# A change to a kernel

A Trainium2 kernel in Tile. Each change is traced through the code before it is run; then its result is given, and at the end why.

## The inputs

From the reference program:

~~~python
D_MODEL = 1024
BATCH = 1
SEQ = 512
DEPTH = 2
GRID_W = 64
CTX_LEN = 256
N_MIXERS = 3
EPS = 1e-6
N_HEADS = 16
N_KV_HEADS = 4
HEAD_DIM = D_MODEL // N_HEADS
Q_PER_KV = N_HEADS // N_KV_HEADS
QKV_DIM = (N_HEADS + 2 * N_KV_HEADS) * HEAD_DIM
ROPE_THETA = 10000.0
Q_BLOCK = 128
POOL_WINDOWS = (2, 4, 8, 16)
POOL_GROUP = D_MODEL // len(POOL_WINDOWS)
SSM_D_INNER = 2 * D_MODEL
SSM_HEAD_DIM = 64
SSM_HEADS = SSM_D_INNER // SSM_HEAD_DIM
SSM_GROUPS = 4
SSM_HPG = SSM_HEADS // SSM_GROUPS
SSM_STATE = 128
SSM_CONV = 4
SSM_CHUNK = 128
SSM_GN = SSM_GROUPS * SSM_STATE
SSM_CONV_DIM = SSM_D_INNER + 2 * SSM_GN
SSM_IN_DIM = SSM_D_INNER + SSM_CONV_DIM + 2 * SSM_HEADS
DT_MIN = 0.001
DT_MAX = 0.1
MOE_GROUPS = 4
MOE_EXPERTS_PER_GROUP = 8
MOE_EXPERTS = MOE_GROUPS * MOE_EXPERTS_PER_GROUP
MOE_TOPK = 2
MOE_HIDDEN = 512
MOE_BLOCK = 256
N_ATTN_LAYERS = (DEPTH + 2) // N_MIXERS
N_POOL_LAYERS = (DEPTH + 1) // N_MIXERS
N_SSM_LAYERS = DEPTH // N_MIXERS
~~~

The reference program's inputs, by name, type and shape:

~~~text
x: float32 [1, 512, 1024]
c: float32 [1, 1024]
ctx: float32 [1, 256, 1024]
c_ctx: float32 [1024]
w_ada: float32 [2, 1024, 6144]
b_ada: float32 [2, 6144]
norm_mix_g: float32 [2, 1024]
norm_ffn_g: float32 [2, 1024]
final_norm_g: float32 [1024]
attn_w_qkv: float32 [1, 1024, 1536]
attn_w_o: float32 [1, 1024, 1024]
attn_q_norm_g: float32 [1, 64]
attn_k_norm_g: float32 [1, 64]
pool_w: float32 [1, 4, 256, 256]
pool_scale: float32 [1, 1024]
ssm_w_in: float32 [0, 1024, 5184]
ssm_conv_w: float32 [0, 4, 3072]
ssm_conv_b: float32 [0, 3072]
ssm_dt_bias: float32 [0, 2, 32]
ssm_a_log: float32 [0, 2, 32]
ssm_d: float32 [0, 2, 32]
ssm_norm_g: float32 [0, 2048]
ssm_w_out: float32 [0, 2048, 1024]
moe_w_router_group: float32 [2, 1024, 4]
moe_w_router_expert: float32 [2, 1024, 32]
moe_w_gate_up: float32 [2, 32, 1024, 1024]
moe_w_down: float32 [2, 32, 512, 1024]
~~~

## The kernel

This version passes the check below. Parts that the changes do not touch are left out, as marked.

~~~python
from collections import deque
from contextlib import ExitStack, nullcontext
import numpy as np
import concourse.bass as bass
import concourse.tile as tile
from concourse import bacc, mybir
from concourse.bass import ds
from concourse.bass_utils import run_bass_kernel_spmd
F32 = mybir.dt.float32
F32R = mybir.dt.float32r
BF16 = mybir.dt.bfloat16
I32 = mybir.dt.int32
AF = mybir.ActivationFunctionType
ALU = mybir.AluOpType
AX = mybir.AxisListType.X
PSUM = bass.MemoryType.PSUM
D = 1024
KD = D // 128
SEQ = 512
NT = SEQ // 128
CTX = 256
NC_ = CTX // 128
NKEY = SEQ + CTX
# ... lines 24 to 28 left out
NE = 32
NG = 4
EPG = NE // NG
NPAIR = NE // 2
CAP = 64
GRID_W = 64
WINDOWS = (2, 4, 8, 16)
# ... lines 36 to 42 stand in the diff
               ("thr", 8), ("edge", 4 * 16), ("cos", NT * HD), ("sin", NT * HD)):
    _C[_n] = (_off, _off + _w)
    _off += _w
NCONST = _off
def make_consts():
# ... lines 48 to 54 left out
    put("iota", np.arange(SEQ)[None] + 1)
# ... lines 56 to 61 left out
    edge = [np.float32(w) / (np.minimum(t + w // 2, SEQ) - np.maximum(t - w // 2, 0)).astype(np.float32) for w in WINDOWS]
    put("edge", np.concatenate(edge)[None])
    nf = HD // 4
    inv = (np.float32(10000.0) ** (-np.arange(nf, dtype=np.float32) / np.float32(nf))).astype(np.float32)
# ... lines 66 to 74 left out
class Stream:
# ... lines 76 to 80 left out
    def add(self, src, shape):
        self.todo.append((src, shape))
    def fill(self, limit=None):
        if limit is not None:
            self.limit = limit
        while self.todo and self.out < self.limit:
            src, shape = self.todo.popleft()
# ... lines 88 to 101 left out
    def __init__(self, pool, bufs, names=None):
        self.pool, self.bufs, self.names = pool, bufs, names or {}
    def tile(self, shape, dt, tag=None, name=None, bufs=None):
        tag = self.names.get(tag, tag)
        return self.pool.tile(shape, dt, tag=tag, name=name, bufs=self.bufs[tag])
# ... lines 107 to 110 left out
    def tile(self, shape, dt, tag=None, name=None, bufs=None):
        self.n[tag] += 1
        return self.tiles[tag][self.n[tag] % len(self.tiles[tag])]
class Kernel:
    def __init__(self, tc, a, out, stop=None):
        self.tc, self.nc, self.a, self.out, self.stop = tc, tc.nc, a, out, stop
    def build(self):
        tc, nc, a = self.tc, self.nc, self.a
        with ExitStack() as es:
            self.es = es
            pool = lambda s, name, bufs=1, **k: s.enter_context(tc.tile_pool(name=name, bufs=bufs, **k))
            self.pool = pool
            self.cp = pool(es, "const")
            self.sm = pool(es, "small", 2)
# ... lines 125 to 129 left out
                self.attention_layer(sa)
            if self.stop == "attn":
                return self.dump_x()
# ... lines 133 to 141 stand in the diff
                        unit()
                    return self.dump_x()
                self.pool_layer(comb)
                if self.stop == "pool":
                    return self.dump_x()
                self.route()
# ... lines 148 to 151 left out
    def load_x(self):
        self.xt = [self.big([128, 2, D], F32, "x") for _ in range(2)]
        for j in range(NT):
            self.nc.sync.dma_start(self.x(j), self.a["x"][j * 128:(j + 1) * 128])
    def x(self, j):
        return self.xt[j // 2][:, j % 2]
    def load_consts(self):
# ... lines 159 to 165 left out
        self.xc = self.big([128, NC_, D], F32, "xc")
# ... lines 167 to 171 left out
        self.tcol, self.w32, self.w4, self.thr, self.edge = g("tcol"), g("w32"), g("w4"), g("thr"), g("edge")
        self.tri_b = cp.tile([128, 128], BF16, name="tri_b")
        self.ones_b = cp.tile([128, 128], BF16, name="ones_b")
        nc.vector.memset(self.ones_b, 1.0)
        self.cols = cp.tile([128, 48], F32, name="cols")
        self.AB = {}
        self.biases = [cp.tile([128, 512], F32, name=f"bias{i}") for i in range(2)]
        for t in self.biases:
            nc.gpsimd.memset(t, 0.0)
        self.gates = [cp.tile([128, 512], F32, name=f"gates{i}") for i in range(2)]
    def load_late_consts(self):
        n = self.cst.shape[1]
        self.nc.sync.dma_start(self.cst[:, 128:], self.a["consts"][:, 128:n])
    def plan_stream(self):
        a = self.a
        st = self.st = Stream(self.nc, self.s8)
        def ada(i, b, ks=range(KD)):
            for k in ks:
                st.add(a["w_ada"][i][k * 128:(k + 1) * 128, b * 2048:(b + 1) * 2048], [128, 2048])
        def cols(w, n):
            for h in range(2):
                st.add(w[h * 512:(h + 1) * 512, n * 512:(n + 1) * 512].rearrange("(k p) n -> p k n", p=128), [128, 4, 512])
        ada(0, 0)
        cols(a["attn_w_qkv"], 2)
        cols(a["attn_w_qkv"], 0)
# ... lines 197 to 207 stand in the diff
                    st.add(a["moe_w_gate_up"][i, e, q * 256:(q + 1) * 256].rearrange("(k p) n -> p k n", p=128), [128, 2, D])
        def down(i, p):
            for q in range(2):
# ... lines 211 to 221 stand in the diff
        p = ps.tile([128, 512], F32, tag="tr", name="pc")
        nc.tensor.transpose(p[:, :48], self.rowsA, self.ident[:48, :48])
        nc.vector.tensor_copy(self.cols, p[:, :48])
        self.cond = self.cp.tile([128, KD, 32], F32, name="cond")
# ... lines 226 to 235 stand in the diff
        for c in range(2 if i == b == 0 else 1):
            nc.sync.dma_start(self.ada_b.rearrange("(j c) n -> j c n", c=32)[:, c], bias)
    def ada_part(self):
        nc = self.nc
        k, j = divmod(self.ada_k, 4)
        if j == 0:
            self.ada_w = self.st.get()
        nc.tensor.matmul(self.ada_ps[32 * j:32 * j + 32], self.cond[:, k], self.ada_w[:, j * 512:(j + 1) * 512],
                         start=(k == 0), stop=(k == KD - 1), tile_position=(0, 32 * j))
        if j == 3:
            self.st.done()
        self.ada_k += 1
        if self.ada_k == 4 * KD:
            self.ada_rows = self.sm.tile([128, 512], F32, name="ada_rows", bufs=1)
            nc.vector.tensor_add(self.ada_rows, self.ada_ps, self.ada_b)
    def ada_some(self, n, to_end=False):
        for _ in range(n):
            i, b, k = next(self.ada, (0, 0, None))
            if k is None:
                return
            if k == 0:
                self.ada_begin(self.ps, i, b)
            if k < 4 * KD:
                self.ada_part()
            if k == 4 * KD - 1 and not to_end:
                return
            if k == 4 * KD:
                self.ada_end(self.ps3)
    def ada_end(self, ps, tag="tr"):
        nc = self.nc
        i, b = self.ada_ib
        rows = self.ada_rows
        if b:
            q = slice(64 * (b - 1), 64 * b)
            nc.vector.tensor_copy(self.gates[i][q], rows[q])
        p = ps.tile([128, 512], F32, tag=tag, name="pa")
        pv = p.rearrange("p (n j c) -> p n j c", n=4, c=32)
        for n in range(4):
            nc.tensor.transpose(p[:, n * 128:(n + 1) * 128], rows[:, n * 128:(n + 1) * 128], self.ident)
        gains = {1: self.cols[:, 16 + 8 * i:24 + 8 * i], 4: self.cols[:, 32 + 8 * i:40 + 8 * i]}
        tv = lambda z: z.rearrange("p (j n) -> p n j", j=2)
        for m in (2 * b, 2 * b + 1):
            if m in (2, 5):
                continue
            for cond in range(2 if (i == 0 and m < 2) else 1):
                t = self.cp.tile([128, KD], F32, name=f"mod{i}{m}{cond}")
                j0 = 2 * (m % 2)
                src = pv[:, :, j0:j0 + 2, cond]
                if m in gains:
                    nc.vector.scalar_tensor_tensor(tv(t), src, 1.0, tv(gains[m]), op0=ALU.add, op1=ALU.mult)
                else:
                    nc.vector.tensor_copy(tv(t), src)
                self.AB[i, m, cond] = t
    def row_bcast(self, bank, i, m, g):
        nc = self.nc
        for h in range(2):
            j = (0 if m == 2 else 2) + h
            p = bank("tr")
            nc.tensor.matmul(p, self.ident[:, 32 * j:32 * j + 1].to_broadcast([128, 128]), self.gates[i], start=True, stop=True)
            nc.vector.tensor_copy(g[:, h * 512:(h + 1) * 512], p)
    def rstd_of(self, ss, n, d, name, fill=None):
        nc, sm = self.nc, self.sm
        v = sm.tile([128, n], F32, name=name + "v")
        nc.vector.tensor_scalar(v, ss, 1.0 / d, EPS, op0=ALU.mult, op1=ALU.add)
        r = sm.tile([128, n], F32, name=name + "r")
        nc.scalar.activation(r, v, AF.Sqrt)
        if fill:
            fill()
        nc.vector.reciprocal(r, r)
        t = sm.tile([128, n], F32, name=name + "t")
        nc.vector.tensor_mul(t, r, r)
        nc.vector.tensor_mul(t, t, v)
        nc.vector.tensor_scalar(t, t, -0.5, 1.5, op0=ALU.mult, op1=ALU.add)
        nc.vector.tensor_mul(r, r, t)
        return r
    def sumsq(self, xs, outs):
        nc = self.nc
        ss = self.sm.tile([128, len(xs)], F32, name="ss")
        for j, x in enumerate(xs):
            junk = outs[j]
# ... lines 316 to 320 left out
    def big(self, shape, dt, name):
        return self.s8.tile(shape, dt, tag="s8", name=name)
    def split(self, w, hi, lo, eng=None):
        self.nc.scalar.activation(hi, w, AF.Copy)
        (eng or self.nc.vector).tensor_tensor(lo, w, hi.bitcast(F32), op=ALU.subtract)
# ... lines 326 to 345 left out
    def attention_layer(self, sa):
# ... lines 347 to 351 left out
        self.ps = Banks(pool(sa, "psA", 1, space=PSUM), {"o": 1, "ada": 1}, {"lg": "ada"})
        with ExitStack() as s1:
            self.ps3 = Banks(pool(s1, "psP", 1, space=PSUM), {"mm": 3, "tr": 3})
            self.project(s1)
        self.ps3 = Banks(pool(sa, "psS", 1, space=PSUM), {"S": 2, "PT": 2}, {"tr": "PT"})
        self.pp = pool(sa, "P", 2)
        self.attend()
    def project(self, s1):
        nc, a, st, pool, sm, ps, ps3 = self.nc, self.a, self.st, self.pool, self.sm, self.ps, self.ps3
        ap = self.ap
# ... lines 362 to 368 stand in the diff
        st.fill(KD + 2)
        st.limit = 3
        nc.sync.dma_start(rope.rearrange("p a t d -> p (a t d)"), a["consts"][:, _C["cos"][0]:_C["sin"][1]])
# ... lines 372 to 375 left out
        xn = [self.big([128, 2, D], F32, "xn") for _ in range(3)]
        xnj = lambda j: xn[j // 2][:, j % 2]
        def square(js, n, eng, ss):
            x, o = self.xc[:, js[n] - NT] if js[n] >= NT else self.x(js[n]), xnj(js[n])
            if eng is nc.scalar:
                nc.scalar.activation(o, x, AF.Square, accum_out=ss[:, n:n + 1])
# ... lines 382 to 390 left out
        ss = sm.tile([128, 2], F32, name="ss2")
# ... lines 392 to 400 left out
                p = ps3.tile([128, 512], F32, tag="tr", name="ph")
# ... lines 402 to 408 left out
        def h_make(cond, k):
            tg = f"q{k % 3 + 1}"
            h32 = tp.tile([128, 512], F32, tag=tg, bufs=2, name="h32")
            if cond == 0:
# ... lines 413 to 415 left out
                hi, lo = (hT[z, k // 4][:, k % 4] for z in range(2))
            else:
                hi, lo = (hT[z, 2][:, k:k + 2].rearrange("p k t -> p (k t)") for z in range(2))
# ... lines 419 to 426 left out
        for _ in range(4 * KD):
            self.ada_part()
        js = range(NT)
        ss = sm.tile([128, NT], F32, name="ss4")
        square(js, 0, nc.scalar, ss)
        self.ada_end(ps3)
        for part in range(2):
# ... lines 434 to 441 left out
        for _ in range(4):
# ... lines 443 to 445 left out
        for j, eng in enumerate((nc.scalar, nc.gpsimd, nc.vector, nc.gpsimd)):
# ... lines 447 to 457 left out
        def turned(ch, j, p, meanwhile):
            nh, tab = (8, tabs["q"]) if ch < 2 else (NKV, tabs["k"])
            w = nh * HD
            sq = tp.tile([128, 512], F32, tag="q2", name="sq", bufs=2)
# ... lines 462 to 466 left out
            ss = sm.tile([128, nh], F32, name=f"ssh{nh}")
# ... lines 468 to 497 left out
                pt = self.ps3.tile([128, 512], F32, tag="tr", name="pqt")
# ... lines 499 to 555 left out
        self.last = lambda: place(*hl)
        self.ada_some(16)
    def attend(self):
        nc, st, sm, ps, ps3 = self.nc, self.st, self.sm, self.ps, self.ps3
# ... lines 560 to 590 left out
        def values(n, cs):
            kp, qt, gp, _ = steps[n]
# ... lines 593 to 606 left out
        def whole(z):
            while z:
                z.popleft()()
        N = len(steps)
        out = {}
        for n in range(N + 3):
            if n < N:
                if n % (N // 2) == 0:
                    for part in range(2):
                        self.ohl[n // (N // 2), part] = self.big([128, 4, SEQ], F32R, "ohl")
                scores(n)
            if 0 < n <= N:
                d = [turn(n - 1, c2) for c2 in range(2)]
                nc.scalar.activation(*d[0], AF.Copy)
            if n < N:
# ... lines 622 to 628 stand in the diff
                d = turn(n - 1, 2)
                (nc.vector.tensor_copy if n % 2 else nc.scalar.copy)(*d)
            if n == 4:
                self.last()
            if n == N - 4:
                self.ada_some(999, True)
# ... lines 635 to 638 left out
            if n == N - 2:
                st.limit = 1
                w1, work = self.weight_parts()
                for _ in range(4):
# ... lines 643 to 658 left out
        fw = self.fw = self.big([128, 2, D], F32, "fw")
        last = None
        for j in range(NT):
            p = self.out_product(j, w2)
            if j == 0:
                self.row_bcast(self.bank, 0, 5, fw[:, 0])
            if last:
                last()
            self.out_add(1, j, p)
            y, yT = (self.pp.tile([128, D], F32, tag="P", name="y") for _ in range(2))
            nc.scalar.activation(yT[:, 512:], self.x(j)[:, 512:], AF.Square, accum_out=self.ssh[1][:, j:j + 1])
            ss = sm.tile([128, 1], F32, name="ss1")
            nc.vector.tensor_add(ss, self.ssh[0][:, j:j + 1], self.ssh[1][:, j:j + 1])
# ... lines 672 to 678 stand in the diff
        return (self.ps if tag == "lg" else self.ps3).tile([128, 512], F32, tag=tag, name="pb")
    def prepare_out(self):
        self.gw = self.big([128, 2, D], F32, "gw")
        self.row_bcast(self.bank, 0, 2, self.gw[:, 0])
        self.nc.sync.dma_start(self.gw[:, 1], self.a["w_router"][0].rearrange("p k n -> p (k n)"))
    def prepare_route(self):
        self.router(0, self.gw[:, 1])
# ... lines 686 to 689 left out
    def out_add(self, n, j, p):
        nc = self.nc
        sl = slice(n * 512, (n + 1) * 512)
# ... lines 693 to 695 left out
    def router(self, i, dst):
        nc = self.nc
        w = dst.rearrange("p (k n) -> p k n", n=128)
        A, B = self.AB[i, 4, 0], self.AB[i, 3, 0]
        p = self.bank("tr")
        for k in range(KD):
            nc.tensor.matmul(p[:, :128], B[:, k:k + 1].to_broadcast([128, 128]), w[:, k], start=(k == 0), stop=(k == KD - 1))
        self.bw = self.sm.tile([128, NG + NE], F32, name="bw", bufs=1)
        nc.vector.tensor_copy(self.bw, p[:, :NG + NE])
        nc.vector.tensor_tensor(w, w, A[:, :, None].to_broadcast([128, KD, 128]), op=ALU.mult)
        self.wr = w
    def norm_begin(self):
        self.parts = [[self.big([128, 2, D], F32R, "xnp") for _ in range(2)] for _ in range(2)]
        self.L = self.sm.tile([128, NT, NG + NE], F32, name="L", bufs=1)
        self.lg = self.bank("lg")
    def split_norm(self, j, y, eng):
# ... lines 712 to 734 stand in the diff
        L = self.L
        G = L[:, :, 0:NG]
# ... lines 737 to 744 stand in the diff
        og = t([NT, NG], "og")
        first(og, G, m4, self.w4, NG)
        v.tensor_scalar(og, og, -1.0, BIG, op0=ALU.add, op1=ALU.mult)
        le = t([NT, NE], "le")
        for j in range(NT):
            v.tensor_tensor(le[:, j].rearrange("p (g e) -> p g e", g=NG), L[:, j, NG:].rearrange("p (g e) -> p g e", g=NG),
                            b(og[:, j], EPG), op=ALU.add)
        oh, top = [], []
        for c in range(2):
            top.append(t([NT], f"v{c}"))
            v.tensor_reduce(top[c], le, axis=AX, op=ALU.max)
            oh.append(t([NT, NE], f"oh{c}"))
# ... lines 757 to 770 stand in the diff
        thr = t([8], "thr")
        nr = t([1], "nr")
        v.tensor_scalar(thr, self.thr, cnt, None, op0=ALU.is_lt)
        v.tensor_reduce(nr, thr, axis=AX, op=ALU.add)
        self.rounds = t([1], "rounds", I32)
        v.tensor_copy(self.rounds, nr)
# ... lines 777 to 782 stand in the diff
        t = lambda shape, name, dt=F32: mp.tile([128] + shape, dt, name="r_" + name)
        G, top = self.L[:, :, 0:NG], self.top
        pg = t([NT, NG], "pg")
        v.tensor_tensor(pg, G, self.m4[:, :, None].to_broadcast([128, NT, NG]), op=ALU.subtract)
        nc.scalar.activation(pg, pg, AF.Exp)
        gate = t([NT], "gate")
        v.tensor_reduce(gate, pg, axis=AX, op=ALU.add)
# ... lines 790 to 795 left out
        v.tensor_scalar(den, e2, 1.0, None, op0=ALU.add)
# ... lines 797 to 801 left out
        v.tensor_tensor(whl[:, 1], w, whl[:, 0].bitcast(F32), op=ALU.subtract)
        return whl
    def slots(self):
        nc, mp, pm, v = self.nc, self.mp, self.pm, self.nc.vector
# ... lines 806 to 812 stand in the diff
            rc = t([NT], f"rc{c}")
            v.tensor_reduce(rc, tmp, axis=AX, op=ALU.add)
# ... lines 815 to 821 stand in the diff
                nc.tensor.matmul(pw[:, :3 * NE], ro[:, c, j], rhs[:, c, j].rearrange("p a b -> p (a b)"), start=(n == 0), stop=(n == 7))
                n += 1
        sl = t([3, NE], "sl")
        v.tensor_copy(sl.rearrange("p a b -> p (a b)"), pw[:, :3 * NE])
        self.sinv, self.sw = t([NPAIR], "sinv"), t([NPAIR], "sw")
        for e in range(2):
            q = slice(64 * e, 64 * e + 64)
            v.tensor_copy(self.sinv[q], sl[q, 0, e::2])
            v.tensor_tensor(self.sw[q], sl[q, 1, e::2], sl[q, 2, e::2], op=ALU.add)
    def gather(self, i, k, OH, n, xe):
        nc, pm = self.nc, self.pm
# ... lines 833 to 840 stand in the diff
        if k % 2:
            nc.vector.tensor_scalar(xe, p[:, :n], A[:, k:k + 1], B[:, k:k + 1], op0=ALU.mult, op1=ALU.add)
        else:
            nc.scalar.activation(xe, p[:, :n], AF.Identity, bias=B[:, k:k + 1], scale=A[:, k:k + 1])
    def up(self, xe, off, weights, before=lambda k: None, after=lambda k: None):
        nc, mp, pm = self.nc, self.mp, self.pm
        pg = pm.tile([128, 512], F32, tag="g", name="pgate")
        pu = pm.tile([128, 512], F32, tag="u", name="pup")
        for k in range(KD):
            before(k)
            w = weights(k)
            for h, p in enumerate((pg, pu)):
                for e in range(2):
                    nc.tensor.matmul(p[64 * e:64 * e + 64], xe(k)[:, off + 64 * e:off + 64 * e + 64],
                                     w[e][:, h * 512:(h + 1) * 512], start=(k == 0), stop=(k == KD - 1), tile_position=(0, 64 * e))
            after(k)
        s = mp.tile([128, 512], F32, name="silu")
        nc.scalar.activation(s, pg, AF.Silu)
        act = mp.tile([128, 512], F32, name="act")
        nc.vector.tensor_mul(act, s, pu)
        return act
    def turn_act(self, act):
        nc, mp, pm = self.nc, self.mp, self.pm
        pt = pm.tile([128, 512], F32, tag="t", name="paT")
        for j in range(4):
            nc.tensor.transpose(pt[:, j * 128:(j + 1) * 128], act[:, j * 128:(j + 1) * 128], self.ident)
        aT = mp.tile([128, 4, 128], F32, name="aT")
        nc.scalar.activation(aT.rearrange("p a b -> p (a b)"), pt, AF.Copy)
        return aT
    def down(self, aT, weights, w, gf, after=lambda k: None):
        nc, mp, pm = self.nc, self.mp, self.pm
        py = [pm.tile([128, 512], F32, tag="y", name="py") for _ in range(2)]
        for j in range(4):
            wd = weights(j)
            for h in range(2):
                for e in range(2):
                    nc.tensor.matmul(py[h][64 * e:64 * e + 64], aT[:, j, 64 * e:64 * e + 64], wd[e][:, h * 512:(h + 1) * 512],
# ... lines 878 to 896 stand in the diff
            xs = self.x(j)[:, h * 512:(h + 1) * 512]
            nc.vector.tensor_add(xs, xs, p)
        return [lambda j=j, h=h: unit(j, h) for h in range(2) for j in range(NT)]
    def overflow(self, i, gf):
        nc, tc, mp, a = self.nc, self.tc, self.mp, self.a
        rko = mp.tile([128, NT, NE], F32, name="rko")
        wtok = mp.tile([128, 2, NT, NE], F32, name="wtok")
        banks, self.pm = self.pm, Fixed(self.pm)
        pm = self.pm
        wts = [self.big([128, 2, D], F32, "wo") for _ in range(2)]
        nc.vector.tensor_copy(rko, self.rk)
        n = nc.values_load(self.rounds[0:1, 0:1], min_val=0, max_val=8,
                           skip_runtime_bounds_check_because="a count of at most 8 thresholds")
        with tc.For_i(0, n, 1):
# ... lines 911 to 918 left out
            with tc.For_i(0, NPAIR, 1) as p:
# ... lines 920 to 929 left out
                pw = pm.tile([128, 512], F32, tag="t", name="pwo")
# ... lines 931 to 938 left out
                xe = self.big([128, KD, 128], F32, "xeo")
# ... lines 940 to 945 left out
                act = self.up(lambda k: xe[:, k], 0, lambda k: load("moe_w_gate_up", k))
                y = self.down(self.turn_act(act), lambda k: load("moe_w_down", k), w, gf)
                for unit in self.combine(y, s[:, 4:5]):
                    unit()
        self.pm = banks
    def one_hot(self, g):
        nc = self.nc
        OH = self.big([128, NT, 512], F32R, "OH")
        for j in range(NT):
            nc.vector.tensor_tensor(OH[:, j].rearrange("p (e s) -> p e s", e=8),
# ... lines 956 to 961 stand in the diff
        xe, G, comb = {}, deque(), deque()
        def gathers(g):
            OH = self.one_hot(g)
            def unit(k):
                if k % 4 == 0:
                    xe[g, k // 4] = self.big([128, 4, 512], F32, "xe")
                self.gather(i, k, OH, 512, xe[g, k // 4][:, k % 4])
            G.extend((g, k, unit) for k in range(KD))
        def some(q):
            if q:
                g, k, unit = q.popleft()
                unit(k)
        def combs(n):
            for _ in range(n):
                if comb:
                    comb.popleft()()
        hold = {}
        def weights(k):
# ... lines 980 to 1021 stand in the diff
        gw = self.gw = self.big([128, 2, D], F32, "gw")
        psc = self.big([128, D], F32, "psc")
        pw = self.pw = self.big([128, 8, 256], F32, "pw")
        nc.sync.dma_start(gw[:, 1], a["w_router"][1].rearrange("p k n -> p (k n)"))
# ... lines 1026 to 1032 stand in the diff
            nc.gpsimd.tensor_tensor(pw[:, 2 * g:2 * g + 2], pw[:, 2 * g:2 * g + 2],
# ... lines 1034 to 1046 stand in the diff
            if eng is None:
                nc.scalar.activation(outs[j], self.x(j), AF.Copy, scale=r[:, j:j + 1])
            else:
                eng.tensor_scalar(outs[j], self.x(j), r[:, j:j + 1], 0.0, op0=ALU.mult, op1=ALU.add)
    def pool_layer(self, comb):
# ... lines 1052 to 1059 stand in the diff
            ab = self.big([128, 3, SEQ + 2 * PAD], F32, "pab")
            h = ab[:, 0]
            nc.gpsimd.memset(h[:, :PAD], 0.0)
            nc.gpsimd.memset(h[:, PAD + SEQ:], 0.0)
            p = pm.tile([128, 512], F32, tag=("y", "c")[k // 2 % 2], name="pt")
            for j in range(NT):
# ... lines 1066 to 1126 stand in the diff
        yield
    def final(self, comb):
        nc = self.nc
        o = [self.big([128, D], F32, "o") for _ in range(NT)]
        r = self.rstd_of(self.squares(comb, o), NT, D, "n4")
        for j in range(NT):
            nc.vector.scalar_tensor_tensor(o[j], self.x(j), r[:, j:j + 1], self.gn, op0=ALU.mult, op1=ALU.mult)
            nc.sync.dma_start(self.out[j * 128:(j + 1) * 128], o[j])
def lay_out(inputs):
# ... lines 1136 to 1143 left out
    wr = np.zeros((2, 128, KD, 128), np.float32)
# ... lines 1145 to 1161 left out
~~~

## The check

Each version is built for the chip and then run in the instruction-level simulator with its race detector on. The run must end, and the outputs must be finite and agree with the reference within bounds. A version can fail by a data race, a semaphore race, a deadlock, NaN or inf, wrong values, a read of memory that it has not written, or a refusal by the build. The simulator fills memory that was never written with NaN and refuses most reads of bytes that still belong to an earlier tile. Tile gives a tile its slot at its first write; tiles of one tag take their slots in the order in which the code first writes them, while other ready work may be reordered; a deadlock over slots is found when the kernel is built.

## Change 1, to the kernel above

~~~diff
--- before.py
+++ after.py
@@ -36,7 +36,9 @@
 EPS = 1e-6
 BIG = 1e30
 S8_SLOTS = 21
-RING = 8
+RING = 9
+ORDER = [x for p in range(1, NPAIR - 1) for x in (("up", p), ("down", p - 1))]
+ORDER = [("up", 0)] + ORDER + [("down", NPAIR - 2), ("up", NPAIR - 1), ("down", NPAIR - 1)]
 _C = {}
 _off = 0
 for _n, _w in (("ident", 128), ("tri", 128), ("iota", SEQ), ("iota2", 128), ("tcol", NT), ("w32", NE), ("w4", NG),
@@ -133,9 +135,10 @@
             with ExitStack() as sm:
                 self.mp = pool(sm, "moe", 1)
                 self.pm = Banks(pool(sm, "psmoe", 1, space=PSUM),
-                                {"g": 1, "u": 1, "t": 1, "y": 2, "ga": 1, "c": 2}, {"tr": "y", "lg": "g"})
+                                {"g": 1, "u": 1, "t": 1, "y": 2, "ga": 1, "c": 2}, {"tr": "y", "lg": "g", "ada": "y"})
                 self.bank = lambda tag: self.pm.tile([128, 512], F32, tag=tag, name="pb")
-                self.route()
+                self.ada_begin(self.pm, 1, 1)
+                self.route(28)
                 comb = self.moe(0, self.prepare_pool())
                 if self.stop == "moe0":
                     for unit in comb:
@@ -197,11 +200,11 @@
         cols(a["attn_w_qkv"], 1)
         ada(0, 1)
         ada(0, 2)
-        for b in range(3):
-            ada(1, b)
+        ada(1, 0)
         for n in range(2):
             for h in range(2):
                 st.add(a["attn_w_o"][:, 4 * h:4 * h + 4, n * 512:(n + 1) * 512], [128, 4, 512])
+        ada(1, 1)
         def up(i, p):
             for q in range(4):
                 for e in (2 * p, 2 * p + 1):
@@ -211,11 +214,10 @@
                 for e in (2 * p, 2 * p + 1):
                     st.add(a["moe_w_down"][i, e, q * 256:(q + 1) * 256].rearrange("(k p) n -> p k n", p=128), [128, 2, D])
         for i in range(2):
-            for p in range(NPAIR + 1):
-                if p < NPAIR:
-                    up(i, p)
-                if p:
-                    down(i, p - 1)
+            for part, p in ORDER:
+                (up if part == "up" else down)(i, p)
+            if i == 0:
+                ada(1, 2)
     def cond_columns(self, ps):
         nc = self.nc
         nc.scalar.activation(self.rowsA[0:16], self.rowsA[0:16], AF.Silu)
@@ -226,10 +228,10 @@
         nc.vector.memset(self.cond, 0.0)
         for c in range(2):
             nc.vector.tensor_copy(self.cond[:, :, c], self.cols[:, 8 * c:8 * c + 8])
-    def ada_begin(self, ps, i, b):
+    def ada_begin(self, ps, i, b, tag="ada"):
         nc = self.nc
         self.ada_ib = i, b
-        self.ada_ps = ps.tile([128, 512], F32, tag="ada", name="ada_ps")
+        self.ada_ps = ps.tile([128, 512], F32, tag=tag, name="ada_ps")
         self.ada_k = 0
         self.ada_b = self.biases[(3 * i + b) % 2]
         bias = self.a["b_ada"][i, b * 2048:(b + 1) * 2048].rearrange("(j n) -> j n", j=4)
@@ -362,7 +364,7 @@
         tp = pool(s1, "tmpA", 1)
         rope = self.big([128, 2, NT, HD], F32, "rope")
         gq = ap.tile([128, 2, HD], F32, name="gq")
-        self.ada = iter([(i, b, k) for i, b in ((0, 1), (0, 2), (1, 0), (1, 1), (1, 2)) for k in range(4 * KD + 1)])
+        self.ada = iter([(i, b, k) for i, b in ((0, 1), (0, 2), (1, 0)) for k in range(4 * KD + 1)])
         self.ada_begin(ps, 0, 0)
         st.fill(KD)
         self.load_x()
@@ -622,7 +624,7 @@
                 expo(n)
             if 0 < n <= N:
                 nc.vector.tensor_copy(*d[1])
-            self.ada_some(4 + n % 2)
+            self.ada_some(2)
             if n >= 3:
                 values(n - 2 if n % 2 else n - 3, range(3) if n % 2 else range(3, 6))
             if 0 < n <= N:
@@ -672,7 +674,9 @@
             r = self.rstd_of(ss, 1, D, "n1")
             nc.vector.tensor_scalar(y, self.x(j), r, None, op0=ALU.mult)
             self.split_norm(j, y, nc.gpsimd)
-            last = lambda j=j, y=y, yT=yT: self.logits(j, y, yT)
+            def last(j=j, y=y, yT=yT):
+                self.turn_norm(y, yT)
+                self.logits(j, yT)
         last()
         st.fill(9)
     def bank(self, tag):
@@ -712,23 +716,24 @@
         hi, lo = (self.parts[z][j // 2][:, j % 2] for z in range(2))
         self.nc.scalar.activation(hi, y, AF.Copy)
         eng.tensor_tensor(lo, y, hi.bitcast(F32), op=ALU.subtract)
-    def logits(self, j, y, yT):
-        nc = self.nc
-        yT = yT.rearrange("p (k t) -> p k t", t=128)
+    def turn_norm(self, y, yT, tag="tr"):
+        nc = self.nc
         for h in range(2):
-            p = self.bank("tr")
+            p = self.bank(tag)
             for k in range(4):
                 nc.tensor.transpose(p[:, k * 128:(k + 1) * 128], y[:, (4 * h + k) * 128:(4 * h + k + 1) * 128], self.ident)
-            d = yT[:, 4 * h:4 * h + 4].rearrange("p k t -> p (k t)")
+            d = yT[:, h * 512:(h + 1) * 512]
             if h == 0:
                 nc.scalar.activation(d, p, AF.Copy)
             else:
                 nc.vector.tensor_copy(d, p)
+    def logits(self, j, yT):
+        nc = self.nc
         p = self.lg[:, j * 128:(j + 1) * 128]
         for k in range(KD):
-            nc.tensor.matmul(p, yT[:, k], self.wr[:, k], start=(k == 0), stop=(k == KD - 1))
+            nc.tensor.matmul(p, yT[:, k * 128:(k + 1) * 128], self.wr[:, k], start=(k == 0), stop=(k == KD - 1))
         nc.vector.tensor_tensor(self.L[:, j], p[:, :NG + NE], self.bw, op=ALU.add)
-    def route(self):
+    def route(self, ada=0):
         nc, mp, pm, v = self.nc, self.mp, self.pm, self.nc.vector
         t = lambda shape, name, dt=F32: mp.tile([128] + shape, dt, name="r_" + name)
         b = lambda z, n: z.unsqueeze(len(z.shape)).to_broadcast(list(z.shape) + [n])
@@ -737,8 +742,8 @@
         m4 = t([NT], "m4")
         v.tensor_reduce(m4, G, axis=AX, op=ALU.max)
         def first(oh, src, best, order, n):
-            v.tensor_tensor(oh, src, b(best, n), op=ALU.is_ge)
-            v.tensor_tensor(oh, oh, order[:, None, :].to_broadcast([128, NT, n]), op=ALU.mult)
+            for j in range(NT):
+                v.scalar_tensor_tensor(oh[:, j], src[:, j], best[:, j:j + 1], order, op0=ALU.is_ge, op1=ALU.mult)
             s = t([NT], f"s{n}")
             v.tensor_reduce(s, oh, axis=AX, op=ALU.max)
             v.tensor_tensor(oh, oh, b(s, n), op=ALU.is_equal)
@@ -757,14 +762,14 @@
             first(oh[c], le, top[c], self.w32, NE)
             if c == 0:
                 v.scalar_tensor_tensor(le, oh[0], -BIG, le, op0=ALU.mult, op1=ALU.add)
-        M = t([NT, NE], "M")
+        M = t([NT, NE], "M", BF16)
         v.tensor_add(M, oh[0], oh[1])
-        Mb = t([NT, NE], "Mb", BF16)
-        v.tensor_copy(Mb, M)
+        for _ in range(ada):
+            self.ada_part()
         pr = pm.tile([128, 512], F32, tag="u", name="pr")
         for j in range(NT + 1):
             for z in range(min(j + 1, NT)):
-                nc.tensor.matmul(pr[:, j * NE:(j + 1) * NE], self.tri_b if z == j else self.ones_b, Mb[:, z],
+                nc.tensor.matmul(pr[:, j * NE:(j + 1) * NE], self.tri_b if z == j else self.ones_b, M[:, z],
                                  start=(z == 0), stop=(z == min(j, NT - 1)))
         cnt = t([1], "cnt")
         v.tensor_reduce(cnt, pr[:, NT * NE:(NT + 1) * NE], axis=AX, op=ALU.max)
@@ -777,6 +782,8 @@
         rk = self.rk = t([NT, NE], "rk")
         v.scalar_tensor_tensor(rk.rearrange("p a b -> p (a b)"), pr[:, :NT * NE], 1.0, M.rearrange("p a b -> p (a b)"),
                                op0=ALU.add, op1=ALU.mult)
+        for _ in range(4 * KD - ada if ada else 0):
+            self.ada_part()
         self.oh, self.top, self.m4, self.pr, self.M = oh, top, m4, pr, M
     def shares(self):
         nc, mp, v = self.nc, self.mp, self.nc.vector
@@ -806,7 +813,9 @@
         t = lambda shape, name, dt=F32: mp.tile([128] + shape, dt, name="r_" + name)
         b = lambda z, n: z.unsqueeze(len(z.shape)).to_broadcast(list(z.shape) + [n])
         oh, rk, whl = self.oh, self.rk, self.shares()
-        ro, rhs = self.big([128, 2, NT, 128], F32R, "ro"), self.big([128, 2, NT, 3, NE], F32R, "rhs")
+        yield
+        both = self.big([128, 2, NT, 128 + 3 * NE], F32R, "ro")
+        ro, rhs = both[:, :, :, :128], both[:, :, :, 128:].rearrange("p c j (z e) -> p c j z e", z=3)
         tmp = t([NT, NE], "tmp")
         for c in range(2):
             v.tensor_mul(tmp, oh[c], rk)
@@ -815,7 +824,8 @@
             v.tensor_tensor(ro[:, c], self.iota2[:, None, :].to_broadcast([128, NT, 128]), b(rc, 128), op=ALU.is_equal)
             for z, src in enumerate((self.tcol, whl[:, 0, c].bitcast(F32), whl[:, 1, c].bitcast(F32))):
                 v.tensor_tensor(rhs[:, c, :, z], oh[c], b(src, NE), op=ALU.mult)
-        pw = pm.tile([128, 512], F32, tag="t", name="pw")
+            yield
+        pw = pm.tile([128, 512], F32, tag="c", name="pw")
         n = 0
         for c in range(2):
             for j in range(NT):
@@ -833,8 +843,8 @@
         A, B = self.AB[i, 4, 0], self.AB[i, 3, 0]
         p = pm.tile([128, 512], F32, tag="t" if k % 2 else "ga", name="pga")
         z = 0
-        for part in range(2):
-            for j in range(NT):
+        for j in range(NT):
+            for part in range(2):
                 nc.tensor.matmul(p[:, :n], self.parts[part][j // 2][:, j % 2, k * 128:(k + 1) * 128], OH[:, j], start=(z == 0),
                                  stop=(z == 2 * NT - 1))
                 z += 1
@@ -878,19 +888,21 @@
                                      start=(j == 0), stop=(j == 3), tile_position=(0, 64 * e))
             after(j)
         y = self.big([128, 2, D], F32R, "y")
+        t = [mp.tile([128, 512], F32, name="yt", bufs=2) for _ in range(2)]
         for h in range(2):
             q = slice(h * 512, (h + 1) * 512)
-            t = mp.tile([128, 512], F32, name="yt", bufs=2)
-            nc.vector.scalar_tensor_tensor(t, py[h], w, gf[:, q], op0=ALU.mult, op1=ALU.mult)
-            nc.scalar.activation(y[:, 0, q], t, AF.Copy)
-            nc.vector.tensor_tensor(y[:, 1, q], t, y[:, 0, q].bitcast(F32), op=ALU.subtract)
+            nc.vector.scalar_tensor_tensor(t[h], py[h], w, gf[:, q], op0=ALU.mult, op1=ALU.mult)
+            nc.scalar.activation(y[:, 0, q], t[h], AF.Copy)
+        for h in range(2):
+            q = slice(h * 512, (h + 1) * 512)
+            nc.vector.tensor_tensor(y[:, 1, q], t[h], y[:, 0, q].bitcast(F32), op=ALU.subtract)
         return y
-    def combine(self, y, inv):
+    def combine(self, y, inv, tags=("c",)):
         nc, mp, pm = self.nc, self.mp, self.pm
         P = mp.tile([128, SEQ], F32R, name="scat", bufs=2)
         nc.vector.tensor_scalar(P, self.iota, inv, None, op0=ALU.is_equal)
         def unit(j, h):
-            p = pm.tile([128, 512], F32, tag="c", name="pc")
+            p = pm.tile([128, 512], F32, tag=tags[j % len(tags)], name="pc")
             for part in range(2):
                 nc.tensor.matmul(p, P[:, j * 128:(j + 1) * 128], y[:, part, h * 512:(h + 1) * 512], start=(part == 0),
                                  stop=(part == 1))
@@ -956,6 +968,11 @@
                                     self.iota[:, None, 0:CAP].to_broadcast([128, 8, CAP]),
                                     self.rk[:, j, 8 * g:8 * g + 8, None].to_broadcast([128, 8, CAP]), op=ALU.is_equal)
         return OH
+    def early(self, i):
+        if i == 0:
+            self.ada_end(self.pm)
+            yield
+        yield from self.slots()
     def moe(self, i, late=None):
         nc, mp, pm, st = self.nc, self.mp, self.pm, self.st
         gf = self.fw[:, 0]
@@ -980,42 +997,51 @@
             if k % 2 == 0:
                 hold[0] = [st.get(), st.get()]
             return hold[0][0][:, k % 2], hold[0][1][:, k % 2]
+        self.overflow(i, gf)
         gathers(0)
-        self.overflow(i, gf)
+        early = self.early(i)
         st.limit = RING
-        aT = None
-        for p in range(NPAIR + 1):
-            if p < NPAIR:
+        aT, act = {}, None
+        for part, p in ORDER:
+            if part == "up":
                 g = p // 4
                 def before(k):
                     while G and G[0][0] == g and G[0][1] <= k + 1:
                         some(G)
                 def after(k):
+                    if p == 0:
+                        next(early, None)
                     if k % 2:
                         st.done(2)
                         combs(2)
                         if p % 4 == 3 and k >= 5:
                             some(G)
-                act = self.up(lambda k: xe[g, k // 4][:, k % 4], (p % 4) * 128, weights, before, after)
-            if p == 0:
-                self.slots()
-            if p in (NPAIR - 3, NPAIR - 1):
-                next(late, None)
-            if p % 4 == 2 and p < NPAIR - 2:
-                gathers(p // 4 + 1)
-            if p < NPAIR:
-                combs(8)
-            if p:
+                act = (p, self.up(lambda k: xe[g, k // 4][:, k % 4], (p % 4) * 128, weights, before, after))
+                if p == 0:
+                    for _ in early:
+                        pass
+                    aT[0] = self.turn_act(act[1])
+                if p % 4 == 2 and p < NPAIR - 2:
+                    gathers(g + 1)
+                if p in (NPAIR - 3, NPAIR - 2):
+                    next(late, None)
+                if p == NPAIR - 1:
+                    nc.scalar.activation(self.sm.tile([128, 1], F32, name="warm", bufs=1), self.rk[:, 0, 0:1], AF.Sqrt)
+            else:
                 def after_down(j):
                     if j % 2:
                         st.done(2)
                         some(G)
-                        if p == NPAIR:
+                        if p == NPAIR - 1:
                             combs(4)
-                y = self.down(aT, weights, self.sw[:, p - 1:p], gf, after_down)
-                comb.extend(self.combine(y, self.sinv[:, p - 1:p]))
-            if p < NPAIR:
-                aT = self.turn_act(act)
+                if p not in aT:
+                    aT[p] = self.turn_act(act[1])
+                if p < NPAIR - 1:
+                    combs(8)
+                y = self.down(aT.pop(p), weights, self.sw[:, p:p + 1], gf, after_down)
+                comb.extend(self.combine(y, self.sinv[:, p:p + 1], ("c",) if p < NPAIR - 1 else ("c", "g", "c", "u")))
+            if part == "down" and act[0] > p:
+                aT[act[0]] = self.turn_act(act[1])
         return comb
     def prepare_pool(self):
         nc, a = self.nc, self.a
@@ -1026,7 +1052,6 @@
         nc.sync.dma_start(psc, bcast_rows(a["pool_scale"], D))
         nc.sync.dma_start(pw, a["pool_w"].rearrange("g (k p) n -> p (g k) n", p=128))
         yield
-        self.router(1, gw[:, 1])
         self.row_bcast(self.bank, 1, 2, gw[:, 0])
         nc.gpsimd.tensor_tensor(psc, psc, gw[:, 0], op=ALU.mult)
         for g in range(4):
@@ -1034,13 +1059,15 @@
                                     psc[:, None, g * 256:(g + 1) * 256].to_broadcast([128, 2, 256]), op=ALU.mult)
     def squares(self, comb, outs):
         nc = self.nc
-        ss = self.sm.tile([128, NT], F32, name="ss4")
-        while comb:
-            comb.popleft()()
-            j = NT - len(comb) - 1
-            if j >= 0:
-                nc.scalar.activation(outs[j], self.x(j), AF.Square, accum_out=ss[:, j:j + 1])
-        return ss
+        ss = [self.sm.tile([128, NT], F32, name=f"sq{h}") for h in range(2)]
+        for h in range(2):
+            q = slice(h * 512, (h + 1) * 512)
+            for j in range(NT):
+                while len(comb) >= NT * (2 - h) - j:
+                    comb.popleft()()
+                nc.scalar.activation(outs[j][:, q], self.x(j)[:, q], AF.Square, accum_out=ss[h][:, j:j + 1])
+        nc.vector.tensor_add(ss[0], ss[0], ss[1])
+        return ss[0]
     def scaled(self, r, outs):
         nc = self.nc
         for j, eng in enumerate((nc.vector, None, nc.vector, nc.gpsimd)):
@@ -1052,8 +1079,13 @@
         nc, mp, pm, st, sm, pw = self.nc, self.mp, self.pm, self.st, self.sm, self.pw
         xn = [self.big([128, 2, D], F32, "xn") for _ in range(2)]
         xnj = [xn[j // 2][:, j % 2] for j in range(NT)]
-        self.scaled(self.rstd_of(self.squares(comb, xnj), NT, D, "n4"), xnj)
-        diff = [self.big([128, 4, SEQ], F32, "diff") for _ in range(2)]
+        ss = self.squares(comb, xnj)
+        self.ada_begin(pm, 1, 2, "ga")
+        def ada(n):
+            for _ in range(4 * n):
+                self.ada_part()
+        ada(1)
+        self.scaled(self.rstd_of(ss, NT, D, "n4"), xnj)
         PAD = 16
         A, B = self.AB[1, 1, 0], self.AB[1, 0, 0]
         def turned(k):
@@ -1066,61 +1098,94 @@
                 nc.tensor.transpose(p[:, j * 128:(j + 1) * 128], xnj[j][:, k * 128:(k + 1) * 128], self.ident)
             nc.scalar.activation(h[:, PAD:PAD + SEQ], p, AF.Identity, bias=B[:, k:k + 1], scale=A[:, k:k + 1])
             return ab
-        def pooled(k, ab, eng):
+        cur, diff = {}, {}
+        def sums(k, ab, eng):
             g = k // 2
-            win = WINDOWS[g]
-            h, cur, other = (ab[:, z] for z in range(3))
-            eng.tensor_tensor(cur[:, 1:], h[:, 1:], h[:, :-1], op=ALU.add)
+            h, c, other = (ab[:, z] for z in range(3))
+            eng.tensor_tensor(c[:, 1:], h[:, 1:], h[:, :-1], op=ALU.add)
             w, lo, hi = 2, 1, SEQ + 2 * PAD
-            while w < win:
+            while w < WINDOWS[g]:
                 o = w // 2
-                eng.tensor_tensor(other[:, lo + o:hi - o], cur[:, lo:hi - 2 * o], cur[:, lo + 2 * o:hi], op=ALU.add)
-                cur, other, w, lo, hi = other, cur, 2 * w, lo + o, hi - o
+                eng.tensor_tensor(other[:, lo + o:hi - o], c[:, lo:hi - 2 * o], c[:, lo + 2 * o:hi], op=ALU.add)
+                c, other, w, lo, hi = other, c, 2 * w, lo + o, hi - o
             for e, t0 in ((0, PAD), (8, PAD + SEQ - 8)):
-                eng.tensor_tensor(cur[:, t0:t0 + 8], cur[:, t0:t0 + 8], self.edge[:, 16 * g + e:16 * g + e + 8], op=ALU.mult)
-            nc.vector.scalar_tensor_tensor(diff[k // 4][:, k % 4], cur[:, PAD:PAD + SEQ], 1.0 / win, h[:, PAD:PAD + SEQ],
-                                           op0=ALU.mult, op1=ALU.subtract)
+                eng.tensor_tensor(c[:, t0:t0 + 8], c[:, t0:t0 + 8], self.edge[:, 16 * g + e:16 * g + e + 8], op=ALU.mult)
+            cur[k] = c, other
+        def less(k, ab):
+            q = slice(PAD, PAD + SEQ)
+            c, diff[k] = cur.pop(k)
+            nc.vector.scalar_tensor_tensor(diff[k][:, q], c[:, q], 1.0 / WINDOWS[k // 2], ab[:, 0, q], op0=ALU.mult,
+                                           op1=ALU.subtract)
         def project(g):
+            ps = []
             for jj in range(2):
-                p = pm.tile([128, 2, 256], F32, tag=("g", "u")[jj], name="pp")
+                p = pm.tile([128, 2, 256], F32, tag=(("g", "u"), ("y", "t"))[g % 2][jj], name="pp")
                 for j in range(2):
                     for z in range(2):
-                        nc.tensor.matmul(p[:, j], diff[g // 2][:, (2 * g + z) % 4, (2 * jj + j) * 128:(2 * jj + j + 1) * 128],
+                        nc.tensor.matmul(p[:, j], diff[2 * g + z][:, PAD + (2 * jj + j) * 128:PAD + (2 * jj + j + 1) * 128],
                                          pw[:, 2 * g + z], start=(z == 0), stop=(z == 1))
-                xs = self.xt[jj][:, :, g * 256:(g + 1) * 256]
-                nc.vector.tensor_add(xs, xs, p)
+                ps.append(p)
+            return g, ps
+        ss = sm.tile([128, NT, 4], F32, name="ss16")
+        def added(g, ps):
+            q = slice(g * 256, (g + 1) * 256)
+            for jj in range(2):
+                xs = self.xt[jj][:, :, q]
+                nc.vector.tensor_add(xs, xs, ps[jj])
+                for j in (2 * jj, 2 * jj + 1):
+                    junk = mp.tile([128, 256], F32, name="yt", bufs=2)
+                    nc.scalar.activation(junk, self.x(j)[:, q], AF.Square, accum_out=ss[:, j, g:g + 1])
         ab = {}
-        for k in (7, 0, 1, 5):
+        for k in (7, 0, 1, 6, 5):
             ab[k] = turned(k)
-        pooled(0, ab.pop(0), nc.vector)
-        pooled(1, ab.pop(1), nc.vector)
-        for k in (2, 3, 4, 6):
+        ada(2)
+        sums(7, ab[7], nc.gpsimd)
+        sums(5, ab[5], nc.gpsimd)
+        for k in (0, 1):
+            sums(k, ab[k], nc.vector)
+            less(k, ab.pop(k))
+        p0 = project(0)
+        for k in (4, 3):
             ab[k] = turned(k)
-        project(0)
-        for k in (2, 3, 4, 6):
-            pooled(k, ab.pop(k), nc.vector)
-            if k == 3:
-                project(1)
-        pooled(7, ab.pop(7), nc.gpsimd)
-        pooled(5, ab.pop(5), nc.gpsimd)
-        project(2)
-        project(3)
+        ada(2)
+        sums(3, ab[3], nc.gpsimd)
+        sums(6, ab[6], nc.vector)
+        less(6, ab.pop(6))
+        less(7, ab.pop(7))
+        added(*p0)
+        p3 = project(3)
+        ab[2] = turned(2)
+        ada(2)
+        sums(4, ab[4], nc.vector)
+        less(4, ab.pop(4))
+        less(5, ab.pop(5))
+        added(*p3)
+        p2 = project(2)
+        ada(1)
+        self.ada_end(pm, "c")
+        self.router(1, self.gw[:, 1])
+        sums(2, ab[2], nc.vector)
+        less(2, ab.pop(2))
+        less(3, ab.pop(3))
+        p1 = project(1)
+        self.fw1 = self.big([128, 2, D], F32, "fw")
+        added(*p2)
+        added(*p1)
         self.norm_begin()
-        ss = sm.tile([128, NT], F32, name="ss4")
+        st4 = sm.tile([128, NT], F32, name="ss4")
+        nc.vector.tensor_reduce(st4, ss, axis=AX, op=ALU.add)
         nt = [self.big([128, 2, D], F32, "nt") for _ in range(NT)]
+        y, yT = [z[:, 0] for z in nt], [z[:, 1] for z in nt]
+        self.scaled(self.rstd_of(st4, NT, D, "n4"), y)
         for j in range(NT):
-            if j % 2 == 0:
-                nc.scalar.activation(nt[j][:, 0], self.x(j), AF.Square, accum_out=ss[:, j:j + 1])
-            else:
-                nc.vector.scalar_tensor_tensor(nt[j][:, 0], self.x(j), 1.0, self.x(j), op0=ALU.mult, op1=ALU.mult,
-                                               accum_out=ss[:, j:j + 1])
-        self.scaled(self.rstd_of(ss, NT, D, "n4"), [nt[j][:, 0] for j in range(NT)])
+            self.turn_norm(y[j], yT[j], ("tr", "c")[j % 2])
+            if j:
+                self.logits(j - 1, yT[j - 1])
+        self.logits(NT - 1, yT[NT - 1])
+        self.row_bcast(self.bank, 1, 5, self.fw1[:, 0])
         for j in range(NT):
-            self.logits(j, nt[j][:, 0], nt[j][:, 1])
-        for j in range(NT):
-            self.split_norm(j, nt[j][:, 0], nc.gpsimd)
-        self.fw = self.big([128, 2, D], F32, "fw")
-        self.row_bcast(self.bank, 1, 5, self.fw[:, 0])
+            self.split_norm(j, y[j], nc.gpsimd)
+        self.fw = self.fw1
     def prepare_final(self):
         self.gn = self.big([128, D], F32, "gn")
         self.nc.sync.dma_start(self.gn, bcast_rows(self.a["final_norm_g"], D))
~~~

### Trace

1. The diff, in order.
- `RING` becomes 9, and `ORDER` lists the up and down parts.
- psmoe gains the name `ada`→`y`. `ada_begin(pm,1,1)` and `route(28)` come before moe 0.
- The stream has ada(1,0), w_o, ada(1,1), experts of layer 0 in `ORDER`, ada(1,2), experts of layer 1.
- `ada_begin` takes a tag. The attention iterator ends at (1,0), and its loop takes `ada_some(2)`.
- Logits are split into `turn_norm` and `logits`.
- `route`: `first` uses `scalar_tensor_tensor`, M is BF16, ada parts are interleaved.
- `slots` becomes a generator with one tile `both`; pw moves to tag `c`.
- Gather loop order; `down` with two `yt`; `combine` with tags.
- `moe`: overflow first, early work, new order.
- `prepare_pool` drops its router call but keeps `row_bcast(..,1,2,..)`.
- `squares` and `pool_layer` are rewritten, with ada(1,2) inside.

2. Does the stream order match consumption? Attention consumes through ada(1,0); `ada_some(999, True)` at n = N-4 drains 3·33 = 99 steps before the w_o work at N-2. Then `route(28)` runs 28 parts, and `4 * KD - ada` = 4 more: 32 parts, 8 tiles, as added. Layer 0 consumes up 0, up 1, down 0, ..., down 14−, up 15, down 15: the same `ORDER` list drives both sides. ada(1,2) follows, and `pool_layer` takes ada(1)+2+2+2+1 = 8 k-steps, 32 parts. The counts agree.

3. PSUM tags. 1+1+1+2+1+2 = 8 banks. `ada_ps` holds one `y` slot and is last read by the `tensor_add` into `ada_rows` in the 32nd part; `ada_end` takes the other `y` slot. In pool_layer `ga` holds the second `ada_ps`, while gathers are finished. Column tiles write separate quadrants, and a `first_mm` there clears only bits of its own quadrant, as the PSUM page of the Trainium skill states. No conflict appears.

4. `first`: `oh[:, j]` is [128, n], the scalar `best[:, j:j+1]` is [128,1], `order` is [128, n]. The result is (src ≥ best)·order, as before. M in BF16 holds 0 or 1, exact, and the later in1 with a PSUM in0 has only one PSUM tensor, which is legal.

5. `both`: 2·4·224·4 = 7168 bytes, within an 8192-byte slot. `rhs` takes 96 columns = 3·32, and the matmul width `3 * NE` = 96 agrees. The view `rearrange("p a b -> p (a b)")` is contiguous. `sinv` and `sw` are finished by `for _ in early` before down 0 reads them.

6. Slots in moe, 21 in all. x 2, parts 4, fw 1, stream 9 = 16. In up 0: OH 1, both 1, xe 2 make 20. Late in layer 0, after up 13: xe 2, gw, psc, pw make 21, and down 12 wants a y. Is that a deadlock? Group 3's gathers end by up 12's `before(6)`, so the four parts tiles have no later reader and are free. This closes.

7. Slots in pool_layer: x 2, gw, pw, stream 9 = 13; xn 2 = 15; ab 7,0,1,6,5 = 20; ab 4 = 21; ab 3 waits for ab 0 or 1, which `p0 = project(0)`, written earlier, releases. At the end x 2, stream 9, fw1, nt 4, parts 4 = 20; gw is last read by the logits, ahead of the first write of fw1. It fits.

8. `prepare_pool` after the move. `next(late, None)` runs at p = 13 and p = 14. The second trip executes `self.row_bcast(self.bank, 1, 2, gw[:, 0])`. Is its source complete? `row_bcast` issues `nc.tensor.matmul(p, self.ident[:, 32 * j:32 * j + 1].to_broadcast([128, 128]), self.gates[i], start=True, stop=True)`. The moving operand is all of `gates[1]`, 128 partitions by 512, though only row 32·j has weight 1.

9. Who writes `gates[1]`? `ada_end` writes `q = slice(64 * (b - 1), 64 * b)`. For (1,1) that is partitions 0:64, done by `early` during up 0 of layer 0. For (1,2) it is 64:128. Before the change the attention iterator contained (1,1) and (1,2), so both halves were written well before this broadcast. Now (1,2) begins with `self.ada_begin(pm, 1, 2, "ga")` in `pool_layer`, which runs after `comb = self.moe(0, self.prepare_pool())` has been emitted, and its `ada_end(pm, "c")` comes still later.

10. Could an initial fill cover it? `for t in self.biases: nc.gpsimd.memset(t, 0.0)` touches the biases only; `self.gates = [cp.tile(...)]` on the next line has no memset, and the function ends there. No printed line writes partitions 64:128 of `gates[1]` earlier. The memory is in the const pool with its own name, so it was never written and holds NaN. Zero weights do not mask it: each output sums 128 products, 64 of them 0·NaN.

11. Could scheduling save it? Dependencies follow program order, so the write for (1,2), emitted after the read, can only be ordered behind it. Its data is also last in the stream, behind all layer-0 experts. The fault is met on every schedule.

12. Layer 0: `row_bcast(0,2)` follows (0,1) and (0,2), since `ada_some(999, True)` at N-4 has drained them if `prepare_out` comes afterwards; its call site is left out. `row_bcast(1,5)` in pool_layer follows `ada_end` for (1,2), so both halves are then present. `router(1, ...)` moved behind that `ada_end` too, so `AB[1,4,0]` exists. Only the gate m = 2 was left ahead of its second half.

13. Weighing: stream counts, banks and slots close. One certain fault stands: at p = 14 of layer 0 the matmul of `row_bcast(1, 2)` reads partitions 64:128 of `gates[1]`, which nothing has written. The forecast is a read of never-written memory; NaN in `gw`, `psc` and `pw` would be its consequence if the read itself were let through.

Verdict before the run: it reads memory that it has not written, or goes out of bounds (chance of passing: 4 in 100).

### Result

The version read memory that it had not written, or went out of bounds.

~~~text
RuntimeError: Attempt to read data for sbuf tensor gates1_84 (id: 15) accessed memory that's partially uninitialized
~~~

## Trying a fix

Steps 9 and 10 found this: `gates1` in the message is the const tile of `self.gates[1]`, and its uninitialized part is partitions 64:128, still unwritten when `row_bcast` for (1, 2) reads the tile. Finite bytes are needed there before that matmul.

~~~diff
--- before.py
+++ after.py
@@ -183,4 +183,5 @@
             nc.gpsimd.memset(t, 0.0)
         self.gates = [cp.tile([128, 512], F32, name=f"gates{i}") for i in range(2)]
+        nc.gpsimd.memset(self.gates[1], 0.0)
     def load_late_consts(self):
         n = self.cst.shape[1]
~~~

The zeros make the unused half finite, and the identity column gives it weight 0, so the broadcast row is exact. Each `ada_end` copy later replaces its own half, ordered behind the memset and, for (1,2), behind the early read. No tile, slot or bank is added. The remaining risk is a fault in the rewritten `pool_layer` or in layer 1 that this read hid; the slot and bank counts there close, one of them exactly at 21. Chance of passing: 86 in 100.

The patched version passed the check.

The run confirms that `gates1` is now readable before `row_bcast` for (1, 2), and that `pool_layer` and layer 1 hide no second fault under this check; the patched version was not run on a chip. The patch cures the fault: the unused half holds real zeros. It keeps the whole change and adds one write of 128 by 512. Limiting both operands in `row_bcast` to the half that holds row `32 * j` is another place, not tried.

## Why change 1 failed

The deciding rule comes from the code and the message: a matmul reads its whole moving operand, rows of weight zero included, so every partition it names has to be written first.

On a chip, not run, leftover finite bits times zero would do no harm, while NaN or inf bits would spoil `gw`.

The trace in hindsight. Steps 8 to 10 decided it, and they hold: the p = 14 trip, the two halves written by `ada_end`, and no earlier write of 64:128.

Step 11 is false in "Its data is also last in the stream": `plan_stream` adds `ada(1, 2)` when `i == 0`, between the two layers, so all layer-1 experts follow it. The conclusion stands, since the write is emitted after the read.

Step 2 is false in "drains 3·33 = 99 steps": 99 is the iterator's whole length, and `ada_some(16)` and the per-trip `ada_some(2)` calls take some first; `ada_some(999, True)` drains the rest.

Step 12 rested in part on the left-out call site of `prepare_out`; the patched version passes, so its read of `gates[0]` comes late enough. The first result settles the doubt about the zero-weighted rows: the read itself is refused.

To carry over. When a producer that fills part of a tile is moved later, check every earlier reader of the whole tile, including matmul operands whose extra rows meet only zero weights.
